# A change to a kernel

A Trainium2 kernel in raw Bass. Each change is traced through the code before it is run; then its result is given, and at the end why.

## The inputs

From the reference program:

~~~python
D_MODEL = 1024
BATCH = 1
SEQ = 1024
DEPTH = 1
DEC_BATCH = 8
DEC_SEQ = 16
PAST_LEN = 256
CHUNK = 64
HEAD_DIM = 64
D_MIX = D_MODEL
D_FOX = D_MIX // 4
H_FOX = D_FOX // HEAD_DIM
D_BAND = D_MIX // 4
H_BAND = D_BAND // HEAD_DIM
D_LRU = D_MIX // 2
LRU_BLOCKS = 8
LRU_BW = D_LRU // LRU_BLOCKS
LRU_CONV = 4
RGLRU_C = 8.0
BAND_PREV = 8
BAND_LEN = (BAND_PREV + 1) * CHUNK
BAND_KEEP = BAND_PREV * CHUNK
REL_CLIP = 128
N_REL = REL_CLIP + CHUNK
D_FF = 3 * D_MODEL
FFN_CONV = 3
FOX_QBLOCK = 128
RMS_EPS = 1e-6
NEG_INF = -1e30
ATTN_SCALE = HEAD_DIM ** -0.5
SPLIT_SIZES = (D_FOX, D_FOX, D_FOX, H_FOX, D_LRU, D_LRU, D_BAND, D_BAND, D_BAND)
N_IN = 3 * D_FOX + H_FOX + 2 * D_LRU + 3 * D_BAND
kernel_name = 'hybrid_streaming_encoder_step'
~~~

The reference program's inputs, by name, type and shape:

~~~text
x_prompt: float32 [1, 1024, 1024]
x_sample: float32 [8, 16, 1024]
cache_fox_k: float32 [1, 8, 256, 4, 64]
cache_fox_v: float32 [1, 8, 256, 4, 64]
cache_fox_logf: float32 [1, 8, 256, 4]
cache_band_k: float32 [1, 8, 256, 4, 64]
cache_band_v: float32 [1, 8, 256, 4, 64]
state_lru_h: float32 [1, 8, 512]
state_lru_conv: float32 [1, 8, 3, 512]
state_ffn_conv: float32 [1, 8, 2, 3072]
norm_g: float32 [1, 4, 1024]
w_in: float32 [1, 1024, 2564]
b_forget: float32 [1, 4]
lru_conv_w: float32 [1, 4, 512]
lru_conv_b: float32 [1, 512]
lru_wa: float32 [1, 8, 64, 64]
lru_ba: float32 [1, 512]
lru_wx: float32 [1, 8, 64, 64]
lru_bx: float32 [1, 512]
lru_lambda: float32 [1, 512]
rel_bias: float32 [1, 4, 192]
w_out: float32 [1, 1024, 1024]
w_up: float32 [1, 1024, 6144]
ffn_conv_w: float32 [1, 3, 3072]
ffn_conv_b: float32 [1, 3072]
w_down: float32 [1, 3072, 1024]
~~~

## The kernel

This version passes the check below. Parts that the changes do not touch are left out, as marked.

~~~python
import itertools
from contextlib import ExitStack
import concourse.bass as bass
from concourse import mybir
F32 = mybir.dt.float32
F32R = mybir.dt.float32r
BF16 = mybir.dt.bfloat16
ALU = mybir.AluOpType
ACT = mybir.ActivationFunctionType
AX = mybir.AxisListType
P = 128
D = 1024
KD = D // P
SEQ = 1024
NPT = SEQ // P
NS, TS = 8, 16
T = SEQ + NS * TS
NT = T // P
CW = T // 3
PAST = 256
CHUNK, HD = 64, 64
# ... lines 22 to 28 left out
PW = CW
HALF = SEQ // 2
HT = HALF // P
KH = KD // 2
# ... lines 33 to 36 left out
QS = -(HD ** -0.5)
# ... lines 38 to 40 left out
LH = LCONV - 1
LPAD = LH + SEQ + NS * (LH + TS)
LW = LPAD - LH
FH = FCONV - 1
# ... lines 45 to 57 left out
def unit_half(w, u, half):
    n = KD // 2 * (FVW if u == FV else DH)
    return w[:, 2048 * (u % 3) + half * n:2048 * (u % 3) + (half + 1) * n]
def unit_of(w, u):
    width = FVW if u == FV else DH
    return w[:, 2048 * (u % 3):2048 * (u % 3) + KD * width].rearrange("p (k c) -> p k c", k=KD)
MIX_OF_X = [0, 1, 6, 7]
def projection_outputs():
    outs = []
    for u, (kind, _) in enumerate(UNITS):
        first = {"x": 2 * (u - 1), "y": 2 * (u - 3)}.get(kind, 0)
        if kind != "bk":
            outs += [(kind, u, first + c) for c in range(3 if kind in KV else 2)]
    for j, after in enumerate(GATES_AFTER):
# ... lines 72 to 75 left out
OUTS = projection_outputs()
NO = len(OUTS)
# ... lines 78 to 80 left out
def attention_steps():
# ... lines 82 to 95 left out
    units = pairs_of("kf") + with_turns(among_fox, fox) + with_turns(among_band, band)
# ... lines 97 to 99 left out
STEPS = attention_steps()
NSTEP = len(STEPS)
NUNIT = NSTEP // 2
REAL = [n for n, st in enumerate(STEPS) if st[0][0] != "k"]
# ... lines 104 to 106 left out
KEY_TURNS = [n for n, st in enumerate(STEPS) if st[0] == "kt"]
FIRST = {kind: min(n for n in REAL if STEPS[n][0] == kind) for kind in ("pf", "sf", "pb", "sb")}
LAST = {kind: max(n for n in REAL if STEPS[n][0] == kind) for kind in ("pf", "sf", "pb", "sb")}
# ... lines 110 to 120 left out
def key_blocks(step):
    if step[0] == "pf":
        return 0, step[2] + 1
    first = max(0, step[2] - 4)
    return first, step[2] - first + 1
# ... lines 126 to 155 left out
B_CHAIN, B_P2, B_P3, B_S, B_P5, B_P4, B_ST = range(7)
FIRST_G1, FIRST_V1, FIRST_S, FIRST_G2, FIRST_V2 = 0, 1, 2, 3, 7
S1, S2, S4, GATE, S3, VAL, W11 = range(1, 8)
SUM1, SUM2, SUM4, SUM3 = range(1, 5)
def split_count(j, name):
    if isinstance(j, int) and j == 0:
# ... lines 162 to 167 stand in the diff
STATES_AT, STATE_ROWS_AT = range(4, 10), range(8, 14)
X1_BACK_AT = range(8, 8 + 2 * NT, 2)
LAST_STEPS = range(NSTEPS_D - 4, NSTEPS_D)
DOWN_STEPS = []
# ... lines 172 to 180 left out
        self.eng, self.sem, self.base, self.n = eng, sem, 0, 0
# ... lines 182 to 185 left out
def encoder_step(nc, i, o):
    with ExitStack() as ctx:
        def sb(name, shape, dt=F32, stack=ctx):
            return stack.enter_context(nc.sbuf_tensor(name, shape, dt))
        def sem(name):
            return ctx.enter_context(nc.semaphore(name))
# ... lines 192 to 199 left out
        with ExitStack() as s:
            act_hi = sb("act_hi", [P, KD, T], F32R, s)
            act_lo = sb("act_lo", [P, KD, T], F32R, s)
# ... lines 203 to 218 left out
        sb("region_a", [P, 2 * KD * T])
# ... lines 220 to 256 left out
        with ExitStack() as s:
            mix_r = sb("mix_r", [P, KD, T], F32R, s)
        mix = sb("mix", [P, KD, T])
# ... lines 260 to 274 left out
        with ExitStack() as s:
            sb("probs_gap", [P, 2 * 2048], F32, s)
            early_hi = sb("early_hi", [P, KD, P], F32R, s)
            early_lo = sb("early_lo", [P, KD, P], F32R, s)
# ... lines 279 to 301 left out
        PS = ctx.enter_context(nc.psum_tensor("PS", [P, 8, 512], F32))
# ... lines 303 to 305 left out
        rel_dram = nc.dram_tensor("rel_scratch", [P, H * 384], F32, kind="Internal")
        f_dram = nc.dram_tensor("f_scratch", [DFF, T], F32, kind="Internal").ap()
        kv_dram = {k + "_scr": nc.dram_tensor(k + "_scratch", [T, DH], F32, kind="Internal").ap() for k in ("bk", "bv")}
# ... lines 309 to 333 left out
        EPSC = 32
# ... lines 335 to 354 left out
        hi_ready = sem("hi_ready")
        lo_ready = sem("lo_ready")
        raw_loaded = [sem("raw_loaded0"), sem("raw_loaded1")]
        w_hi_ready = sem("w_hi_ready")
        w_lo_ready = sem("w_lo_ready")
# ... lines 360 to 365 stand in the diff
        decay_ready = sem("decay_ready")
        root_ready = sem("root_ready")
        lru_done = sem("lru_done")
        lam_exp = sem("lam_exp")
        lam_ready = sem("lam_ready")
# ... lines 371 to 400 left out
        scores_ready = sem("scores_ready")
        scores_used = [sem("scores_used0"), sem("scores_used1")]
# ... lines 403 to 481 left out
        def wait_fk_used(eng, t):
# ... lines 483 to 485 left out
            else:
                eng.wait_ge(out_used, j + 1)
# ... lines 488 to 491 left out
        def mix_parts(i):
            t = W_OUT_ORDER[i]
            cols = slice(t * P, (t + 1) * P)
            if i == 0:
                return mix[:, :, cols], early_hi[:, :, :], early_lo[:, :, :]
            return mix[:, :, cols], act_hi[:, :, cols], act_lo[:, :, cols]
        def ring(r, tiles, spare):
            assert COUNT[FIRST["pb"]] % 4 == 0 and NREAL % 4 == 0
            assert all(STEPS[n][0] == "pb" and STEPS[n][2] == 0 for n in REAL[NREAL - 4:])
# ... lines 501 to 515 left out
        def keys_of(n):
            st = STEPS[n]
            if st[0] == "kt":
                return kt_s[:, 2 * st[1]:2 * st[1] + 2, :, :].rearrange("p b t c -> p (b t c)"), 1024
            cols, w = (slice(0, SEQ), SEQ) if st[1] < 2 else (slice(SEQ, T), P)
            return (kt_f if st[0] == "kf" else kt_b)[:, st[1] % 2, cols], w
        def up_weight(name, part):
            if name == "s2":
                return mix_r[:, KH * part:KH * (part + 1), SEQ:T]
            if name[0] == "s":
                return s_split[:, ("s1", "s3", "s4").index(name), part, :, :]
# ... lines 527 to 545 left out
        def turned_y2(i):
            b0 = 6 if i == NT - 1 else 4
# ... lines 548 to 554 left out
        def first_keys(n):
            assert NO % 2 == 1 and STEPS[n] == ("kf", n)
            if n < 2:
                return PS[:, (6, 4)[n]:(8, 6)[n], :].rearrange("p b c -> p (b c)")
            return PS[:, 3, (n - 2) * P:(n - 1) * P]
        def turned_x(t):
            b0 = 6 - 2 * (t % 2)
# ... lines 562 to 564 left out
        def _(sp):
# ... lines 566 to 571 left out
            def load_half(r, dst, src):
                if r >= 2:
                    sp.wait_ge(w_lo_ready, r - 1)
                sp.dma_start(dst, src).then_inc(raw_loaded[r % 2], 16)
# ... lines 576 to 593 left out
            sp.wait_ge(out_done, NO)
# ... lines 595 to 632 left out
            def load_next_up(j):
                if isinstance(j, int) and j == 0:
                    sp.wait_ge(up_lo_ready, split_count(0, GATE))
# ... lines 636 to 638 left out
                sp.wait_ge(up_lo_ready, split_count(j, VAL))
# ... lines 640 to 648 left out
            def load_down(n):
                tiles, k = divmod(n, FT)
                if n == 0:
                    sp.wait_ge(up_lo_ready, split_count(FT - 1, GATE))
                    sp.wait_ge(sums_ready, sum_count(FT - 1, SUM3))
                elif n == 1:
                    sp.wait_ge(up_lo_ready, split_count(FT - 1, VAL))
# ... lines 656 to 685 left out
        def _(pool):
# ... lines 687 to 707 left out
            for slot, row, src in loads:
                pool.dma_start(chan_rows[row:row + src.shape[0], slot, :], src).then_inc(chan_loaded, 16)
            assert len(loads) == 12
            step(pool.memset(gate_w[:, :, :, :], 0.0))
            for k, name in enumerate(("lru_wa", "lru_wx")):
                src = i[name][0].rearrange("(j two) d e -> two d j e", two=2)
# ... lines 714 to 717 left out
            for s, lot in enumerate(STORES):
                pool.wait_ge(out_used, KV_OUTS[s] + 1)
                for name, t0, n, c in lot:
                    dst = kv_dram.get(name)
                    if dst is None:
                        dst = kv_out[name]
# ... lines 724 to 755 left out
            pool.wait_ge(out_done, last_output(NU - 2) + 1)
            pool.dma_start(cum_b[:, :, :], cum_dram.rearrange("(a h) c -> a h c", a=1).to_broadcast([P, H, SEQ]))\
                .then_inc(cum_loaded, 16)
            pool.wait_ge(out_done, NO)
# ... lines 760 to 766 left out
            pool.wait_ge(scores_ready, 4)
# ... lines 768 to 776 left out
            for b2 in range(2):
                for h in range(H):
                    src = bass.AP(rel_dram, 127 + h * 384, [[pitch - 1, TS], [1, P + TS]])
                    row = 64 * b2 + TS * h
                    pool.dma_start(band_bias_s[row:row + TS, P:SK], src).then_inc(rel_skewed, 16)
            def load_cache_k(name):
                src = i[name][0].rearrange("b (k p) h d -> p b k (h d)", p=P)
                for half, dst in enumerate((cache_k_low, cache_k_high)):
                    pool.dma_start(dst[:, :, :, :], src[:, 4 * half:4 * half + 4]).then_inc(cache_k_loaded, 16)
            def load_cache_v(name):
                src = i[name][0].rearrange("b (k p) h d -> p b k (h d)", p=P)
                for half in range(2):
                    pool.dma_start(cache_v[:, 4 * half:4 * half + 4, :, :], src[:, 4 * half:4 * half + 4])\
# ... lines 790 to 793 left out
            pool.wait_ge(scores_ready, KEY_TURNS[NS // 2 - 1] + 1)
# ... lines 795 to 797 left out
            def fourth_operand(i):
                t, n = W_OUT_ORDER[i] % HT, seconds_until(i + 1)
                pool.wait_ge(t_summed, n)
                left = mix[:, KH:KD, t * P:(t + 1) * P]
                pool.tensor_tensor(left, mix[:, KH:KD, HALF + t * P:HALF + (t + 1) * P], left, ALU.subtract)\
# ... lines 803 to 811 left out
            def first_sums(j):
                pool.wait_ge(up_gate_loaded, j * 16 + 16)
                pool.wait_ge(up_val_loaded, j * 16 + 16)
                if isinstance(j, int) and j == 1:
# ... lines 816 to 822 left out
            def last_sums(j):
                if isinstance(j, int) and j == 1:
# ... lines 825 to 829 left out
                if isinstance(j, int) and j == 1:
# ... lines 831 to 833 left out
                pool.wait_ge(up_lo_ready, split_count(j, GATE))
# ... lines 835 to 846 left out
        def _(act):
            step = Chain(act, act_step)
            def norm_hi(t):
                act.wait_ge(x_turned, t + 1)
                act.activation(act_hi[:, :, t * P:(t + 1) * P], turned_x(t), ACT.Copy).then_inc(hi_ready, 1)
            def split_hi(r, dst):
                act.wait_ge(raw_loaded[r % 2], 16 * (r // 2 + 1))
                act.activation(dst, raw_half(r), ACT.Copy).then_inc(w_hi_ready, 1)
            def split_unit_half(u, half):
                split_hi(2 * u + half, unit_half(w_hi_all, u, half))
            def take_fk(t):
# ... lines 858 to 862 left out
                else:
                    act.wait_ge(out_done, j + 1)
                act.activation(stage[:, j % 2, c, :], PS[:, t % 4, 0:DH], ACT.Copy)\
                   .then_inc(fk_used if c < 2 else out_used, 1)
            act.wait_ge(eps_ready, 1)
            act.activation(stat[:, TMP:TMP + 1], stat[:, EPSC:EPSC + 1], ACT.Sqrt)
            for t in range(NT):
# ... lines 870 to 875 left out
                act.activation(stat[:, RM0 + t:RM0 + t + 1], stat[:, SS0 + t:SS0 + t + 1], ACT.Sqrt,
                               scale=1.0 / D, bias=stat[:, EPSC:EPSC + 1]).then_inc(rms_ready, 1)
# ... lines 878 to 885 left out
            norm_hi(NT - 1)
            for t in range(NT - 3, NT):
                take_fk(t)
            def split_unit(u):
                if u >= 3:
# ... lines 891 to 896 stand in the diff
                banks = PS[:, 3 * (n % 2):3 * (n % 2) + 3, :]
                if n < NFK:
                    pass
                elif kind == "x":
                    act.wait_ge(out_done, n + 1)
                    act.activation(mix[:, MIX_OF_X[j], :].rearrange("p (b c) -> p b c", b=3), banks[:, :, 0:CW],
                                   ACT.Copy).then_inc(out_used, 1)
                    if j == 0:
                        act.wait_ge(chan_turned, 1)
                        act.activation(chan[:, 0:4, :].rearrange("p s c -> p (s c)"), PS[:, 6, :], ACT.Copy)\
                           .then_inc(chan_ready, 1)
                        act.activation(chan[:, 4:6, :].rearrange("p s c -> p (s c)"), PS[:, 7, 0:256], ACT.Copy)\
                           .then_inc(chan_ready, 1)
                        act.wait_ge(lam_exp, 1)
                        act.activation(stat[:, TMP + LT:TMP + 2 * LT], stat[:, TMP:TMP + LT], ACT.Exp, scale=-1.0)\
                           .then_inc(lam_exp_ready, 1)
                elif kind == "y":
                    act.wait_ge(out_done, n + 1)
                    act.activation(mix[:, 2 + j, :].rearrange("p (b c) -> p b c", b=3), banks[:, :, 0:CW],
                                   ACT.Gelu_apprx_tanh).then_inc(out_used, 1)
                elif kind in ("gate_r", "gate_i"):
# ... lines 918 to 921 left out
                    act.wait_ge(out_done, n + 1)
# ... lines 923 to 925 left out
                    act.activation((gate_r, gate_i)[g][:, :].rearrange("p (b c) -> p b c", b=3),
                                   banks[:, :, 0:LW // 3], ACT.Sigmoid, bias=lru_const(5 + g, j)).then_inc(out_used, 1)
                    if g:
                        act.wait_ge(out_used, n + 1)
                        if j == 0:
                            act.wait_ge(lam_ready, 2)
                        step(act.activation(xpad[:, 0:LW], gate_r[:, :], ACT.Tanh, scale=stat[:, SP4 + j:SP4 + j + 1]))
                        act.activation(gate_r[:, :], gate_r[:, :], ACT.Exp, scale=stat[:, SP8 + j:SP8 + j + 1])\
                           .then_inc(decay_ready, 1)
                        act.activation(xpad[:, 0:LW], xpad[:, 0:LW], ACT.Sqrt).then_inc(root_ready, 1)
                elif kind in KV:
                    act.wait_ge(out_done, n + 1)
                    for part in range(2 if kind == "bv" else 1):
                        if staged >= 2:
                            act.wait_ge(stage_stored[staged % 2], 16 * stores_until(staged % 2, staged - 2))
                        ins = act.activation(stage[:, staged % 2, :, :], banks[:, :, DH * part:DH * (part + 1)], ACT.Copy)
                        staged += 1
                    if kind == "fv":
                        ins = act.activation(logf[:, 3 * j:3 * j + 3, :], banks[:, :, DH:FVW], ACT.Copy)
# ... lines 945 to 950 stand in the diff
                    if kind == "fq" and j == 0:
                        act.wait_ge(state_turned, 1)
                        act.activation(state_rows[0:36, :], PS[0:36, 7, :], ACT.Copy).then_inc(rows_ready, 1)
                        act.wait_ge(fa_arg_ready, 1)
                        act.activation(stat[:, TMP + 72:TMP + 108], stat[:, TMP + 36:TMP + 72], ACT.Exp, scale=-1.0)\
# ... lines 956 to 959 left out
                if n + 1 == NO or OUTS[n + 1][0] not in ("gate_r", "gate_i"):
# ... lines 961 to 963 left out
            def widths(n):
                st = STEPS[n]
                return SK if st[0][0] == "s" else P * key_blocks(st)[1]
            def turned_back(r):
# ... lines 968 to 976 left out
                w = 3 * P if STEPS[n][0][0] == "s" else widths(n)
                act.activation(probs_t_of(r)[:, 0:w], PS[:, 4:6, :].rearrange("p b c -> p (b c)")[:, 0:w], ACT.Copy)\
                   .then_inc(probs_t_ready, 1)
            def exponent(n):
                r = COUNT[n]
                act.wait_ge(scores_used[n % 2], n // 2 + 1)
# ... lines 983 to 994 stand in the diff
            def out_split(q):
                if q == 0:
                    act.wait_ge(scores_ready, LAST["sb"] + 1)
                if q == 6:
# ... lines 999 to 1005 stand in the diff
                if is_real(m + 1):
                    exponent(2 * (m + 1) + 1)
                if is_real(m):
                    turned_back(COUNT[2 * m + 1])
                if is_real(m + 2):
                    exponent(2 * (m + 2))
                elif m + 2 < NUNIT:
                    take_keys(2 * (m + 2) + 1)
# ... lines 1014 to 1018 left out
            act.wait_ge(scores_ready, NSTEP)
# ... lines 1020 to 1024 left out
            def part_hi(source, dst):
                return act.activation(dst, source, ACT.Copy)
# ... lines 1027 to 1030 left out
            def gate_hi(j):
                act.wait_ge(up_gate_loaded, j * 16 + 16)
                part_hi(raw[:, 0, :], up_w[:, 0, :]).then_inc(up_hi_ready, 1)
# ... lines 1034 to 1041 left out
            def h2_half(i):
# ... lines 1043 to 1045 left out
                if t < NPT:
                    k0, k1 = (0, KD) if not is_second(i) else (KH, KD) if is_left(t) else (0, KH)
                    act.activation(mix[:, k0:k1, c0:c0 + P], turned[:, k0:k1, :], ACT.Copy).then_inc(h2_kept, 1)
                act.activation(act_hi[:, :, c0:c0 + P], turned, ACT.Copy).then_inc(h2_hi, 1)
            def down_hi(n):
                if n >= 4:
                    act.wait_ge(step_done, n - 3)
                elif n == 0:
                    act.wait_ge(p5_done, FT - 1)
                elif n == 2:
                    act.wait_ge(p7_done, FT - 1)
                elif n == 3:
                    act.wait_ge(s_done, FT)
                act.wait_ge(dw_loaded[n % 2], 16 * (n // 2 + 1))
                act.activation(down_weight(n, 0), raw[:, n % 2, :], ACT.Copy).then_inc(dw_hi_ready, 1)
                act.wait_ge(f_loaded[n % 2], 16 * (n // 2 + 1))
                act.activation(f_split[:, n % 4, 0, :], f_loaded_into(n), ACT.Copy).then_inc(f_hi_ready, 1)
            def take_bank(done, count, bank, out, copied):
                act.wait_ge(done, count)
                act.activation(out, PS[:, bank, :], ACT.Copy).then_inc(copied, 1)
            gate_left, gate_right = gate_pad[:, FH:FH + HALF], gate_pad[:, FH + HALF:FH + SEQ]
            val_left, val_right = val_sum[:, 0:HALF], val_sum[:, HALF:SEQ]
            def sample_rows(j, bank):
                act.wait_ge(s_done, j + 1)
                if not (isinstance(j, int) and j == 0):
                    act.wait_ge(s_turned, j)
                act.activation(s_rows[:, :], PS[:, bank, 0:2 * P], ACT.Copy).then_inc(s_taken, 1)
            def sample_gate(j):
                act.wait_ge(s_turned, j + 1)
                act.activation(gate_pad[:, FH + SEQ:].rearrange("p (b c) -> p b c", b=NS)[:, :, FH:],
                               PS[:, B_ST, 0:P].rearrange("p (b c) -> p b c", b=NS), ACT.Copy).then_inc(gate_evac, 1)
            def up_tile(j, first=False, last=False):
                if first:
# ... lines 1079 to 1082 left out
                if first:
                    act.wait_ge(fconv_ready, 1)
                else:
                    gelu(j - 1)
                take_bank(p1_done, j, B_CHAIN, gate_left, p1_copied)
                if first:
                    sum_hi(1, "s3", SUM3)
                    t_operand_hi("t3")
# ... lines 1091 to 1104 stand in the diff
                sample_gate(j)
                if last:
                    down_hi(1)
                    gelu(j)
                else:
# ... lines 1110 to 1113 left out
            for t in range(NT):
# ... lines 1115 to 1123 left out
                if t == NT - 1:
                    gate_hi(0)
                step(act.activation(x1[:, :], PS[:, s0:s0 + 2, :].rearrange("p b c -> p (b c)"), ACT.Square,
                                    accum_out=stat[:, SS1 + t:SS1 + t + 1]))
                act.activation(stat[:, SS1 + t:SS1 + t + 1], stat[:, SS1 + t:SS1 + t + 1], ACT.Sqrt, scale=1.0 / D,
# ... lines 1129 to 1137 left out
                act.activation(stat[:, SS2 + t:SS2 + t + 1], stat[:, SS2 + t:SS2 + t + 1], ACT.Sqrt, scale=1.0 / D,
                               bias=stat[:, EPSC:EPSC + 1]).then_inc(x1_sq, 1)
            h2_half(NT - 1)
            sample_rows(0, FIRST_S)
# ... lines 1142 to 1147 left out
            gate_hi(1)
# ... lines 1149 to 1152 left out
            up_tile(1, first=True)
# ... lines 1154 to 1156 left out
            def ffn_rows_out(c):
                act.wait_ge(ffn_turned, c + 1)
                act.activation(ffn_rows[0:18, c * 512:(c + 1) * 512], PS[0:18, 6 + c % 2, :], ACT.Copy)\
                   .then_inc(ffn_rows_ready, 1)
            def square_out(t):
# ... lines 1162 to 1166 left out
                b0 = down_banks(t)
                step(act.activation(square3[:, :], PS[:, b0:b0 + 2, :].rearrange("p b c -> p (b c)"), ACT.Square,
                                    accum_out=stat[:, SS3 + t:SS3 + t + 1]))
                act.activation(stat[:, SS3 + t:SS3 + t + 1], stat[:, SS3 + t:SS3 + t + 1], ACT.Sqrt, scale=1.0 / D,
# ... lines 1171 to 1187 left out
            act.activation(stat[:, SS3 + NT - 1:SS3 + NT], stat[:, SS3 + NT - 1:SS3 + NT], ACT.Sqrt, scale=1.0 / D,
                           bias=stat[:, SS3 + NT:SS3 + NT + 1]).then_inc(f_sq, 1)
        @block.vector
        def _(dve):
# ... lines 1192 to 1238 left out
            def lru_conv(j):
                x = mix[:, MIX_OF_X[j], :]
                dve.wait_ge(out_used, OUTS.index(("x", 1 + j // 2, j)) + 1)
# ... lines 1242 to 1256 left out
            def lru_scan(j):
# ... lines 1258 to 1266 left out
                first = SEQ + LH
                y = mix[:, 2 + j, :]
                dve.wait_ge(out_used, OUTS.index(("y", 3 + j // 2, j)) + 1)
                dve.tensor_tensor(y[:, 0:SEQ], y[:, 0:SEQ], xconv[:, 0:SEQ], ALU.mult)
                ys_ = y[:, SEQ:T].rearrange("p (b c) -> p b c", b=NS)
                last = first + (NS - 1) * pitch
                dve.tensor_tensor(ys_[:, 0:NS - 1, :], ys_[:, 0:NS - 1, :],
                                  xconv[:, first:last].rearrange("p (b c) -> p b c", c=pitch)[:, :, 0:TS], ALU.mult)
                dve.tensor_tensor(ys_[:, NS - 1, :], ys_[:, NS - 1, :], xconv[:, last:last + TS], ALU.mult)
                dve.tensor_copy(lru_state[:, j, 0:1], xconv[:, SEQ - 1:SEQ])
                dve.tensor_copy(lru_state[:, j, 1:9], xconv[:, first + TS - 1:last + TS:pitch]).then_inc(lru_done, 1)
# ... lines 1278 to 1297 left out
            dve.wait_ge(out_used, OUTS.index(("fv", FV, 2)) + 1)
# ... lines 1299 to 1316 left out
            def spread_queries(tile0):
                dve.wait_ge(q_blocks_zero, 1)
                for h in range(H):
                    t, rows = h // 2, slice(64 * (h % 2), 64 * (h % 2) + 64)
                    last = dve.tensor_copy(q_blocks[rows, :, t, TS * h:TS * (h + 1)],
                                           mix[rows, tile0 + t, SEQ:T].rearrange("p (b c) -> p b c", b=NS))
# ... lines 1323 to 1348 left out
                step(dve.tensor_scalar(band_bias_s[:, P:SK], band_bias_s[:, P:SK], -1.0, None, ALU.mult))
                step(dve.tensor_copy(band_bias_s[:, 0:P], band_bias_s[:, P:P + 1].to_broadcast([P, P])))
            def take_scores(n):
                st, s = STEPS[n], n % 2
                src = PS[:, 2 * s:2 * s + 2, :].rearrange("p b c -> p (b c)")
# ... lines 1354 to 1359 stand in the diff
                    dst, w = keys_of(n)
                    dve.tensor_copy(dst, src[:, 0:w]).then_inc(scores_used[0], 1)
                    return
                r = COUNT[n]
                if r == 0:
# ... lines 1365 to 1367 left out
                elif st[0] == "sb":
                    w, bias = SK, band_bias_s[:, :]
                elif st[0] == "pf":
# ... lines 1371 to 1377 left out
                dve.tensor_tensor_reduce(out=probs_of(r)[:, 0:w], in0=src[:, 0:w], in1=bias, scale=1.0, scalar=START,
                                         op0=ALU.add, op1=ALU.min,
                                         accum_out=stat[:, RMIN + r % 4:RMIN + r % 4 + 1]).then_inc(scores_used[s], 1)
            def normalise(r):
                st, s, p_r = STEPS[REAL[r]], r % 2, probs_of(r)
# ... lines 1383 to 1396 left out
            def take_output(v):
                st, bank = STEPS[REAL[2 * v]], 6 + v % 2
                dve.wait_ge(att_out, v + 1)
                if st[0][0] == "s":
                    tile0 = 0 if st[0] == "sf" else 6
                    c0 = SEQ + 2 * TS * st[1]
                    dve.tensor_copy(
                        mix[:, tile0:tile0 + 2, c0:c0 + 4 * TS].rearrange("p t (s x) -> p s t x", s=2),
                        PS[:, bank, 0:P].rearrange("p (s t x) -> p s t x", s=2, t=2)).then_inc(att_out_used, 1)
                else:
                    hp, q = st[1] // 2, st[2]
                    dve.tensor_copy(mix[:, (0 if st[0] == "pf" else 6) + hp, q * P:(q + 1) * P],
                                    PS[:, bank, 0:P]).then_inc(att_out_used, 1)
            def mix_lo(i):
# ... lines 1411 to 1417 stand in the diff
                if is_real(m + 1):
                    normalise(COUNT[2 * (m + 1)])
                if m + 2 < NUNIT:
                    take_scores(2 * (m + 2))
                if is_real(m + 2):
# ... lines 1423 to 1449 left out
            def gate_lo(j):
                dve.wait_ge(up_hi_ready, split_count(j, GATE))
                subtract(up_w[:, 1, :], raw[:, 0, :], up_w[:, 0, :]).then_inc(up_lo_ready, 1)
            def val_lo(j):
                dve.wait_ge(up_hi_ready, split_count(j, VAL))
# ... lines 1455 to 1466 left out
            def token_sums(i):
# ... lines 1468 to 1470 left out
                left = mix[:, 0:KH, t * P:(t + 1) * P]
                right = mix[:, 0:KH, HALF + t * P:HALF + (t + 1) * P]
                low = mix[:, KH:KD, HALF + t * P:HALF + (t + 1) * P]
# ... lines 1474 to 1478 left out
                else:
                    step(dve.tensor_tensor(left, turned[:, 0:KH, :], left, ALU.subtract))
                    dve.tensor_tensor(low, turned[:, KH:KD, :], left, ALU.subtract)
                    dve.tensor_tensor(right, turned[:, KH:KD, :], right, ALU.subtract).then_inc(t_summed, 1)
            for t in range(NT):
# ... lines 1484 to 1487 left out
                if t == NT - 1:
                    gate_lo(0)
# ... lines 1490 to 1510 left out
            def down_lo(n):
                dve.wait_ge(dw_hi_ready, n + 1)
                subtract(down_weight(n, 1), raw[:, n % 2, :], down_weight(n, 0)).then_inc(down_lo_ready, 1)
                dve.wait_ge(f_hi_ready, n + 1)
                subtract(f_split[:, n % 4, 1, :], f_loaded_into(n), f_split[:, n % 4, 0, :]).then_inc(down_lo_ready, 1)
# ... lines 1516 to 1525 left out
            def right_rest(j):
                dve.wait_ge(p3_done, j)
                dve.wait_ge(right_summed, j)
                dve.tensor_tensor(gate_right, gate_right, PS[:, B_P3, :], ALU.add).then_inc(gate_summed, 1)
# ... lines 1530 to 1536 left out
            def convolve(j):
                dve.wait_ge(gate_evac, j + 1)
                if isinstance(j, int) and j == 0:
# ... lines 1540 to 1553 left out
            def make_f(j):
                dve.wait_ge(gelu_ready, j + 1)
                if isinstance(j, int) and j == 0:
# ... lines 1557 to 1561 left out
                first = SEQ + FH
                dve.tensor_tensor(f_out[:, SEQ:T - TS].rearrange("p (b c) -> p b c", c=TS),
                                  PS[:, B_ST, P:2 * P - TS].rearrange("p (b c) -> p b c", c=TS),
                                  gate_conv[:, first:first + (NS - 1) * fpitch]
# ... lines 1566 to 1570 left out
            def up_tile(j, first=False, last=False):
                if not first:
                    val_sums(j - 1)
                val_lo(j)
                if first:
                    sum_lo(1, "s3", S3, SUM3)
                    t_operand_lo("t3", 3)
                else:
                    dve.wait_ge(f_stored, j * 16 - 16)
                make_f(j - 1)
                history(j)
                left_sum(j)
# ... lines 1583 to 1597 stand in the diff
            token_sums(NT - 2)
            h2_low(NT - 1)
            token_sums(NT - 1)
            dve.memset(gate_pad[:, 0:FH], 0.0)
            history(0)
            sum_lo(1, "s1", S1, SUM2)
            dve.wait_ge(t4_ready, HT)
            sum_lo(1, "s2", S2, SUM4)
            gate_lo(1)
# ... lines 1607 to 1609 left out
            sum_lo(1, "s4", S4, SUM4)
            up_tile(1, first=True)
# ... lines 1612 to 1620 left out
            down_lo(1)
            def finish(t):
                dve.wait_ge(f_sq, t + 1)
                inv, b0 = stat[:, SS3 + t:SS3 + t + 1], down_banks(t)
# ... lines 1625 to 1628 left out
                for cols in last_columns(t):
                    w = cols.stop - cols.start
                    ins = dve.scalar_tensor_tensor(
                        y_tmp[:, t % 2, cols],
                        PS[:, b0 + cols.start // 512:b0 + cols.stop // 512, :].rearrange("p b c -> p (b c)"), inv,
# ... lines 1634 to 1638 left out
            for n in range(NSTEPS_D):
# ... lines 1640 to 1644 left out
                if n >= 2:
                    down_lo(n)
# ... lines 1647 to 1653 left out
        def _(pe):
# ... lines 1655 to 1658 left out
            def channels_out(banks, w, width=P, chunks=range(3), passes=range(3)):
                for n in passes:
                    wp, ap = ((0, 0), (0, 1), (1, 0))[n]
                    for k in range(KD):
# ... lines 1663 to 1669 stand in the diff
                pe.wait_ge(y_ready, t + 1)
                if t >= 2:
                    pe.wait_ge(lo_ready, t - 1)
                for k in range(KD):
                    last = turn(turned_x(t)[:, k, :], y_in[:, t % 2, k * P:(k + 1) * P])
                last.then_inc(x_turned, 1)
            def fk_tile(t):
# ... lines 1677 to 1681 left out
                for m, (ap, wp) in enumerate(((0, 0), (0, 1), (1, 0))):
                    for k in range(KD):
                        last = pe.matmul(bank_cols(t % 4, DH), acts[ap][:, k, t * P:(t + 1) * P], w0[wp][:, k, :],
                                         start=(m == 0 and k == 0), stop=(m == 2 and k == KD - 1))
                last.then_inc(fk_done if t % 3 < 2 else out_done, 1)
            def first_fk(half, m):
                ap, wp = ((0, 0), (0, 1), (1, 0))[m]
                for k in range(4 * half, 4 * half + 4):
                    last = pe.matmul(bank_cols(0, DH), acts[ap][:, k, 0:P],
                                     unit_of((w_hi_all, w_lo_all)[wp], 0)[:, k, :],
                                     start=(half == 0 and m == 0 and k == 0), stop=(half == 1 and m == 1 and k == KD - 1))
# ... lines 1693 to 1717 left out
            def turn_first_keys():
                pe.wait_ge(out_used, NO - 1)
                pe.wait_ge(cache_cum_ready, 2)
                pe.wait_ge(k_loaded, 32)
                for n in range(4):
                    for b, c in enumerate(range(NPT) if n < 2 else [NPT]):
                        last = turn(first_keys(n)[:, b * P:(b + 1) * P], k_rows[:, c, (n % 2) * P:(n % 2 + 1) * P])
                    last.then_inc(scores_ready, 1)
            seen = {0}
            w_units = [unit_of(w, 0) for w in (w_hi_all, w_lo_all)]
            for n, (kind, u, j) in enumerate(OUTS):
                if n < NFK:
                    continue
                b0 = 3 * (n % 2)
                if n == NFK:
                    wait_fk_used(pe, 7)
                pe.wait_ge(out_used, n - 1)
                if u is not None and u not in seen:
                    seen.add(u)
                    pe.wait_ge(w_lo_ready, 2 * u + 2)
                    w_units = [unit_of(w, u) for w in (w_hi_all, w_lo_all)]
# ... lines 1739 to 1747 stand in the diff
                    for m, (ap, wp) in enumerate(((0, 0), (0, 1), (1, 0))):
                        for k in range(KD):
                            for c in range(3):
                                t = 3 * j + c
                                width = {"fk": DH, "fv": FVW, "bv": 2 * DH}[kind]
                                moving = w_units[wp][:, k, :, :] if kind == "bv" else w_units[wp][:, k, :]
                                last = pe.matmul(bank_cols(b0 + c, width), acts[ap][:, k, t * P:(t + 1) * P],
                                                 moving, start=(m == 0 and k == 0), stop=(m == 2 and k == KD - 1))
                elif kind in ("gate_r", "gate_i"):
                    pe.wait_ge(conv_ready, j + 1)
                    pe.wait_ge(gate_w_loaded, 64)
                    for c in range(3):
                        last = pe.matmul(bank_cols(b0 + c, LW // 3), gate_w[:, int(kind == "gate_i"), j, :],
                                         xconv[:, c * (LW // 3):(c + 1) * (LW // 3)], start=True, stop=True)
                last.then_inc(out_done, 1)
# ... lines 1763 to 1781 left out
            def turn_keys(n):
                st, s = STEPS[n], n % 2
                pe.wait_ge(scores_used[s], n // 2)
                if STEPS[n] == ("kb", 0):
# ... lines 1786 to 1803 left out
                last.then_inc(scores_ready, 1)
            def prompt_scores(m):
                kind, h, q = STEPS[2 * m]
                fox, t = kind == "pf", h // 2
                kt, tile = (kt_f, t) if fox else (kt_b, 6 + t)
                k0, nk = key_blocks(STEPS[2 * m])
                chunks = [(b, min(4, nk - 4 * b)) for b in range((nk + 3) // 4)]
                for s in range(2):
                    pe.wait_ge(scores_used[s], m)
                    if fox:
                        b, n_b = chunks[-1]
                        pe.matmul(PS[:, 2 * s + b, (n_b - 1) * P:n_b * P], ident_b[:, :], cmask_b[:, :],
                                  start=True, stop=True)
                for b, n_b in chunks:
                    masked = fox and b == len(chunks) - 1
                    c0 = (k0 + 4 * b) * P
                    for s in range(2):
                        rows = slice(64 * s, 64 * s + 64)
                        last = pe.matmul(PS[:, 2 * s + b, 0:n_b * P], mix[rows, tile, q * P:(q + 1) * P],
                                         kt[rows, t, c0:c0 + n_b * P], start=not masked, stop=True,
                                         skip_group_check=masked)
                        if b == len(chunks) - 1:
                            last.then_inc(scores_ready, 1)
            def sample_scores(n):
                st, s = STEPS[n], n % 2
                fox, p = st[0] == "sf", st[1]
                kt = kt_f if fox else kt_b
                pe.wait_ge(scores_used[s], n // 2)
# ... lines 1832 to 1848 left out
                last.then_inc(scores_ready, 1)
            def scores(m):
                kind = STEPS[2 * m][0]
                if kind[0] == "p":
                    prompt_scores(m)
                elif kind[0] == "s":
# ... lines 1855 to 1859 left out
            def turn_probs(r):
                st = STEPS[REAL[r]]
# ... lines 1862 to 1868 left out
            def values(v):
                n = REAL[2 * v]
                st, bank = STEPS[n], 6 + v % 2
# ... lines 1872 to 1892 left out
                else:
                    new = v_f if st[0] == "sf" else v_b
                    for s in range(2):
                        turned = probs_t_of(2 * v + s)
                        new_probs = turned[:, 2 * P:3 * P].rearrange("p (b h c) -> p b h c", b=2, h=H)
                        for t in range(2):
                            c0 = 64 * s + 32 * t
                            for b2 in range(2):
                                b = 2 * (st[1] + s) + b2
                                for k in range(2):
                                    for g in range(2):
                                        col = k * P + 64 * b2 + TS * (2 * t + g)
                                        pe.matmul(PS[64 * g:64 * g + 64, bank, c0 + TS * b2:c0 + TS * (b2 + 1)],
                                                  cache_v[:, b, k, t * P + HD * g:t * P + HD * (g + 1)],
                                                  turned[:, col:col + TS], start=(s, t, b2, k) == (0, 0, 0, 0),
                                                  stop=False, skip_group_check=True)
                            for g in range(2):
                                last = pe.matmul(PS[64 * g:64 * g + 64, bank, c0:c0 + 2 * TS],
                                                 new[:, NPT, t * P + HD * g:t * P + HD * (g + 1)],
                                                 new_probs[:, :, 2 * t + g, :], start=False, stop=True,
                                                 skip_group_check=True)
# ... lines 1914 to 1917 left out
            def early_product(n):
                for piece in range(early_done[0], early_done[0] + n):
# ... lines 1920 to 1922 left out
                    if piece == 6:
                        pe.wait_ge(scores_used[0], NUNIT)
# ... lines 1925 to 1935 left out
            pe.wait_ge(out_used, NO)
# ... lines 1937 to 1976 left out
            def product(bank, weight, moving, start=True, stop=True):
                for m, (wp, xp) in enumerate(((0, 0), (0, 1), (1, 0))):
                    for k in range(KH):
                        last = pe.matmul(PS[:, bank, :], up_weight(weight, wp)[:, k, :], moving(xp)[:, k, :],
                                         start=start and m == 0 and k == 0, stop=stop and m == 2 and k == KH - 1,
                                         skip_group_check=bank == B_CHAIN)
# ... lines 1983 to 1999 left out
            def up_tile(j, first=False):
                pe.wait_ge(up_lo_ready, split_count(j, GATE))
# ... lines 2002 to 2018 left out
                if first:
                    pe.wait_ge(up_lo_ready, split_count(1, S4))
                product(B_P3, "s4", h2_block(KH, HALF)).then_inc(p3_done, 1)
                pe.wait_ge(up_lo_ready, split_count(j, VAL))
                sample_product(B_S)
                pe.wait_ge(u2_copied, j)
                if first:
                    pe.wait_ge(up_lo_ready, split_count(1, S3))
# ... lines 2027 to 2036 left out
            pe.wait_ge(up_lo_ready, split_count(0, GATE))
            product(FIRST_G1, "w12", h2_block(KH, 0), start=False).then_inc(g1_done, 1)
            pe.wait_ge(up_lo_ready, split_count(0, VAL))
# ... lines 2040 to 2135 left out
~~~

## The check

Each version is built for the chip and then run in the instruction-level simulator with its race detector on. The run must end, and the outputs must be finite and agree with the reference within bounds. A version can fail by a data race, a semaphore race, a deadlock, NaN or inf, wrong values, a read of memory that it has not written, or a refusal by the build. The simulator fills memory that was never written with NaN and refuses most reads of bytes that still belong to an earlier tile.

## Change 1, to the kernel above

~~~diff
--- before.py
+++ after.py
@@ -162,6 +162,8 @@
         return {W11: 1, GATE: 2, VAL: 3}[name]
     if isinstance(j, int) and j == 1:
         return 3 + {S1: 1, S2: 2, GATE: 3, S4: 4, VAL: 5, S3: 6}[name]
+    if isinstance(j, int) and j == 2:
+        return 9 + {GATE: 1, S1: 2, S2: 3, S4: 4, S3: 5, VAL: 6}[name]
     return j * 6 + (name - 3)
 def sum_count(j, n):
     return j * 4 + (n - 4)
@@ -360,6 +362,8 @@
         gate_w_loaded = sem("gate_w_loaded")
         out_done = sem("out_done")
         out_used = sem("out_used")
+        act_hi_free = sem("act_hi_free")
+        last_chunks = sem("last_chunks")
         conv_ready = sem("conv_ready")
         fk_done = sem("fk_done")
         fk_used = sem("fk_used")
@@ -891,6 +895,14 @@
                     act.wait_ge(out_done, last_output(u - 3) + 1)
                 for half in range(2):
                     split_unit_half(u, half)
+            def take_keys(n):
+                dst, w = keys_of(n)
+                act.wait_ge(scores_ready, n + 1)
+                if n == 1:
+                    act.wait_ge(act_hi_free, 1)
+                src = first_keys(n) if STEPS[n][0] == "kf" else PS[:, 2:4, :].rearrange("p b c -> p (b c)")[:, 0:w]
+                act.activation(dst, src, ACT.Copy)\
+                   .then_inc(scores_used[1], 1)
             split_unit(2)
             staged, pending = NFK, []
             for n, (kind, u, j) in enumerate(OUTS):
@@ -945,6 +957,15 @@
                     ins.then_inc(out_used, 1)
                 elif kind in ("fq", "bq"):
                     act.wait_ge(conv_ready, LT)
+                    if n == NO - 1:
+                        take_keys(1)
+                        for c in range(2):
+                            act.wait_ge(last_chunks, c + 1)
+                            act.activation(mix[:, 7, c * CW:(c + 1) * CW], banks[:, c, 0:CW], ACT.Copy, scale=QS)
+                        act.wait_ge(out_done, NO)
+                        act.activation(mix[:, 7, 2 * CW:3 * CW], banks[:, 2, 0:CW], ACT.Copy, scale=QS)\
+                           .then_inc(out_used, 1)
+                        continue
                     act.wait_ge(out_done, n + 1)
                     act.activation(mix[:, (0 if kind == "fq" else 6) + j, :].rearrange("p (b c) -> p b c", b=3),
                                    banks[:, :, 0:CW], ACT.Copy, scale=QS).then_inc(out_used, 1)
@@ -983,12 +1004,6 @@
                 p_r = probs_of(r)[:, 0:widths(n)]
                 act.activation(p_r, p_r, ACT.Exp, scale=-1.0, bias=stat[:, RMIN + r % 4:RMIN + r % 4 + 1],
                                accum_out=stat[:, RSUM + r % 4:RSUM + r % 4 + 1]).then_inc(exp_ready, 1)
-            def take_keys(n):
-                dst, w = keys_of(n)
-                act.wait_ge(scores_ready, n + 1)
-                src = first_keys(n) if STEPS[n][0] == "kf" else PS[:, 2:4, :].rearrange("p b c -> p (b c)")[:, 0:w]
-                act.activation(dst, src, ACT.Copy)\
-                   .then_inc(scores_used[1], 1)
             def mix_hi(i):
                 source, hi, _ = mix_parts(i)
                 act.activation(hi, source, ACT.Copy).then_inc(hi_ready, 1)
@@ -999,7 +1014,6 @@
                     act.wait_ge(probs_turned, NREAL - 4)
                 split_hi(R_OUT + q, out_half((w_hi, wx_hi), q))
             assert not is_real(0) and not is_real(1)
-            take_keys(1)
             for m in range(NUNIT):
                 if is_real(m):
                     turned_back(COUNT[2 * m])
@@ -1091,14 +1105,18 @@
                     t_operand_hi("t4")
                     gelu(0)
                 take_bank(p6_done, j, B_CHAIN, gate_right, u2_copied)
+                if first:
+                    sample_rows(j, B_S)
+                    gate_hi(j + 1)
                 if not last:
                     sum_hi(j + 1, "s1", SUM1)
                     sum_hi(j + 1, "s2", SUM2)
                     sum_hi(j + 1, "s4", SUM4)
-                sample_rows(j, B_S)
+                if not first:
+                    sample_rows(j, B_S)
                 if last:
                     down_hi(0)
-                else:
+                elif not first:
                     gate_hi(j + 1)
                 act.wait_ge(f_ready, j)
                 take_bank(p7_done, j, B_CHAIN, val_right, u3_copied)
@@ -1354,6 +1372,8 @@
                 dve.wait_ge(scores_ready, n + 1)
                 if st[0] == "kf":
                     dst, _ = keys_of(n)
+                    if n == 2:
+                        dve.wait_ge(scores_ready, 4)
                     dve.tensor_copy(dst, first_keys(n)).then_inc(scores_used[s], 1)
                     return
                 if st[0][0] == "k":
@@ -1411,7 +1431,7 @@
                 source, hi, lo = mix_parts(i)
                 dve.wait_ge(hi_ready, NT + i + 1)
                 subtract(lo, source, hi).then_inc(lo_ready, 1)
-            dve.wait_ge(out_done, NO)
+            dve.wait_ge(act_hi_free, 1)
             for n in (0, 2, 3):
                 take_scores(n)
             for m in range(NUNIT):
@@ -1583,15 +1603,20 @@
                 if first:
                     t_operand_lo("t4", 4)
                 right_sum(j)
+                if first:
+                    right_rest(j)
+                    gate_lo(j + 1)
                 if not last:
                     sum_lo(j + 1, "s1", S1, SUM2)
-                right_rest(j)
+                if not first:
+                    right_rest(j)
                 if not last:
                     sum_lo(j + 1, "s2", S2, SUM4)
                     sum_lo(j + 1, "s4", S4, SUM4)
+                if last:
+                    down_lo(0)
+                elif not first:
                     gate_lo(j + 1)
-                else:
-                    down_lo(0)
                 convolve(j)
                 if not last:
                     sum_lo(j + 1, "s3", S3, SUM3)
@@ -1663,7 +1688,8 @@
                         for c in chunks:
                             last = pe.matmul(PS[0:width, banks + c, 0:CW], w(wp, k),
                                              acts[ap][:, k, c * CW:(c + 1) * CW],
-                                             start=(n == 0 and k == 0), stop=(n == 2 and k == KD - 1))
+                                             start=(n == 0 and k == 0), stop=(n == passes[-1] != 0 and k == KD - 1),
+                                             skip_group_check=len(passes) < 3)
                 return last
             pe.wait_ge(consts_ready, 2)
             def turn_x(t):
@@ -1739,9 +1765,12 @@
                     if kind == "bv":
                         w_units = [w[:, 0:4096].rearrange("p (s k c) -> p k s c", s=2, k=KD) for w in (w_hi_all, w_lo_all)]
                 if (kind, j) == ("bq", 1):
-                    channels_out(b0, lambda part, k: w_units[part][:, k, P:2 * P], passes=(0, 1))
+                    channels_out(b0, lambda part, k: w_units[part][:, k, P:2 * P], passes=(0, 2)).then_inc(act_hi_free, 1)
                     turn_first_keys()
-                    last = channels_out(b0, lambda part, k: w_units[part][:, k, P:2 * P], passes=(2,))
+                    for c in range(3):
+                        last = channels_out(b0, lambda part, k: w_units[part][:, k, P:2 * P], chunks=(c,), passes=(1,))
+                        if c < 2:
+                            last.then_inc(last_chunks, 1)
                 elif kind in ("x", "y", "fq", "bq"):
                     last = channels_out(b0, lambda part, k: w_units[part][:, k, (j % 2) * P:(j % 2 + 1) * P])
                 elif kind in KV:
~~~

### Trace

1. Diff in order, without judgement.
   - `split_count` gets a case for integer j == 2 (order GATE, S1, S2, S4, S3, VAL).
   - Two semaphores are added, `act_hi_free` and `last_chunks`.
   - `take_keys` moves up and, for n == 1, waits on `act_hi_free`.
   - ACT's branch for the last output calls `take_keys(1)`, then evacuates banks 0, 1 and 2 separately into `mix[:, 7]`, then `continue`s.
   - The old `take_keys(1)` before the attention loop goes.
   - ACT `up_tile(first)` issues `sample_rows(1)` and `gate_hi(2)` before the s1, s2, s4 splits.
   - DVE adds `scores_ready >= 4` for n == 2 and replaces `out_done >= NO` by `act_hi_free >= 1`.
   - DVE `up_tile(first)` moves `right_rest` and `gate_lo(2)` up.
   - PE's `channels_out` changes `stop` and `skip_group_check`. The last output runs passes (0, 2), then the key turns, then pass 1 chunk by chunk.

2. Does the split accumulation of the last output stay correct? Pass tuples (wp, ap) are 0: (0,0), 1: (0,1), 2: (1,0). First call: `start` at n = 0, k = 0 in each of banks 0..2 (NO is odd, so n = NO-1 is even and b0 = 0). `stop` is `n == 2 and k == 7`. Second calls: passes (1,), `start` false, `stop` at k = 7. For `range(3)`, `passes[-1]` is 2, as before. The three products are the same set, so the sum is complete. Continuing after a stop is covered by `skip_group_check=len(passes) < 3`. On the chip, the Trainium skill's PSUM page says `last_mm` has no observable effect and a later matmul without `first_mm` adds where the bit is set. Key turns go to banks 6-7, 4-5 and 3, never 0..2, so their clearing of bits cannot reach this sum. Closed.

3. Is `act_hi` really free at the increment? It rides on the last matmul of pass 2 (k = 7, c = 2). The TensorE page states that matmuls complete in program order. Remaining pass 1 has ap = 1, so it reads `act_lo` and hi weights only. The early writers are `kt_f` writes for n = 0, 2, 3 on DVE and n = 1 on ACT. The alias layout of `kt_f` is left out; before the change `act_lo` was last read before the turns and `act_hi` was the operand still in use, which fits `kt_f` lying over `act_hi`. The printed lines give no contrary evidence.

4. Banks of the key turns against early readers. n = 0: DVE reads banks 6-7 after `scores_ready >= 1` while PE writes 4-5 and 3: different banks. n = 1: ACT reads 4-5 after count 2 while PE writes 3: different. n = 2 and n = 3 share bank 3, columns 0:128 and 128:256. Could DVE read n = 2 while PE turns n = 3 there? The added `dve.wait_ge(scores_ready, 4)` comes before the copy. Pass 1 then touches banks 0..2 only. Closed by that line.

5. Chunk evacuation. PE increments `last_chunks` to 1 after bank 0, to 2 after bank 1, and `out_done` to NO after bank 2. ACT waits 1, 2, NO and reads banks 0, 1, 2. While bank 0 is read, PE writes 1 or 2. Destination columns are 0:384, 384:768, 768:1152, exactly T = 1152. One `out_used` increment on the third copy; ACT is strict FIFO, so count NO covers all three. `conv_ready >= LT` still precedes the overwrite of tile 7.

6. Does this chain deadlock? The turns wait for `out_used >= NO-1`, which ACT gave with the preceding output, and for `cache_cum_ready` and `k_loaded`, which were already needed before the old final pass. ACT then waits `scores_ready >= 2` and `act_hi_free >= 1`; PE reaches both without ACT's help. PE's final pass waits for nobody. No cycle.

7. What does `continue` skip? Among other lines, the test beginning `if n + 1 == NO or ...` and its body, left out. `pending` is evidently its work. The output at NO-2 is followed by a `bq`, so its own test is true and flushes. Unit u+3 does not exist for the last unit. No printed line shows lost work.

8. DVE without `out_done >= NO`: after n = 0, 2, 3 the next take is step 4, needing `scores_ready >= 5`. PE gets there only after `pe.wait_ge(out_used, NO)`, so every later DVE write in attention remains ordered. `scores_used[1]` gets increments from ACT n = 1 and DVE n = 3; PE's first wait on it, for n = 5, is 5//2 = 2, so both are needed. No wait can be met by either one alone.

9. `split_count` for tile 2: GATE 10, S1 11, S2 12, S4 13, S3 14, VAL 15. Tile 1 ends at 3+6 = 9. ACT's order in tile 1 is gate_hi(2), s1, s2, s4; DVE's is gate_lo, s1, s2, s4, then s3. Both match. VAL comes at the top of tile 2: 15. The general formula gives S1 10, S2 11, S4 12, GATE 13, S3 14, VAL 15.

10. Does PE in tile 2 miss the s weights, since its waits for S4 and S3 exist only under `first`? With an integer 2, GATE would be 10 and s1, s2, s4 would be uncovered. The loop calls are left out, but the repeated `isinstance(j, int)` tests show a body traced with a non-integer j. Then the first wait is 2*6+1 = 13, which under the new order is S4, the fourth split: GATE, S1, S2 and S4 are all complete. S3 at 14 and VAL at 15 agree in both orders. Closed, provided tile 2 belongs to that runtime loop.

11. Overwriting `up_w[:, 0]` by gate_hi(2): it still follows `sample_rows(1)`, whose `s_done >= 2` follows `sample_product(B_S)`. The moved s splits did not supply that order. `gate_lo(2)` waits for up_hi_ready 10, so it follows too. Pool's `last_sums(2)` waits 10 or 13; either includes the gate's low part having read `raw[:, 0]`. Its writes are left out.

12. Stall in tile 1? DVE: `right_rest(1)` needs p3_done 1, then gate_lo(2) needs ACT, which needs s_done 2. PE reaches s_done after P3 and VAL (count 8, made at the top of DVE's tile). PE's S3 wait of 9 was also served there. Gate load 48 was already required by tile 2's sums. ACT takes the sample rows earlier, which only helps PE's turn. No cycle in the printed lines.

13. Forecast: no fault follows. The riskiest access is PE's read of tile 2's s weights, closed by the runtime-index count 13; next is bank 3, closed by `scores_ready >= 4`. Residual doubt lies in the omitted loop headers and aliases.

Verdict before the run: it passes the check (chance of passing: 81 in 100).

### Result

The version passed the check. It also gave the right result on a Trainium2 chip.

## Why change 1 passed

A near version failed with a data race:

~~~text
PsumBankConflict: PSUM bank conflict (core 0): DVE READ(PS) and the earlier PE WRITE(PS) both use PSUM bank 3, partitions 0-31, and nothing orders them: the earlier instruction is PE instruction #1623 and engine DVE is only synchronized with PE instructions through #1622.
Prior Instruction I-5559 :  PE Matmult out=[dt.float32@PS_set+1664:[[4096, 128], [1, 128]]] in=[dt.float32@ident_set:[[128, 128], [1, 128]], dt.float32@k_rows_set+2176:[[2304, 128], [1, 128]]] start_tensor_calc=True stop_tensor_calc=True is_transpose=True tile_size=(128, 128) tile_position=(0, 0)  update:S[scores_ready]++1
[cut]
~~~

From that version to this one:

~~~diff
--- before.py
+++ after.py
@@ -1373,4 +1373,6 @@
                 if st[0] == "kf":
                     dst, _ = keys_of(n)
+                    if n == 2:
+                        dve.wait_ge(scores_ready, 4)
                     dve.tensor_copy(dst, first_keys(n)).then_inc(scores_used[s], 1)
                     return
~~~

The easiest place to break is PSUM bank 3. `first_keys(2)` and `first_keys(3)` both lie there, in columns 0:128 and 128:256. The old `dve.wait_ge(out_done, NO)` came after a final PE pass, so it also covered all four key turns. The change replaces it with `act_hi_free`, which PE raises before `turn_first_keys()`. On the ordinary `scores_ready` wait of 3, DVE could then read turn 2's result while PE writes turn 3's.

The near version's message shows this. The PE write is at PS+1664 = 3*512+128, so bank 3, column 128. Its `k_rows` offset 2176 = 8*256+128 is the sample chunk of the second head pair, turn 3. DVE was ordered only through #1622, likely turn 2's matmul, and the conflict is with #1623. `dve.wait_ge(scores_ready, 4)` orders both copies after it. The rule is by bank and partition group, not by column: the message reports it and the PSUM page states it for the chip.

The other key copies are safe. Turn 0 uses banks 6-7 and turn 1 uses banks 4-5, while the remaining pass writes only banks 0 to 2. There ACT reads bank c only after `last_chunks` c+1, or `out_done` NO for the last.

In the FFN, if tile 2 is traced with a runtime index (the loop header is left out), PE's first wait is 13. That count covers GATE, S1, S2 and S4 in the new order, and S3 and VAL keep 14 and 15.

The trace in hindsight. Step 4 decided it: it asked about a read of turn 2 against the write of turn 3 in one bank, and closed it with the right line. Step 3 (`kt_f` lying over `act_hi`), step 7 (`pending` is "evidently its work") and step 10 (tile 2 in a runtime loop) rested on left-out lines. The simulator pass shows no race or wrong value from these on that run, and the separate chip run gave the right result. The near run confirms only step 4's hazard. Step 9's counts recompute: tile 2 is 10 to 15 in both orders, with GATE at 10 in the new order and 13 in the general formula.

To carry over. When an early wait replaces one that came after a whole run of PE writes, check each reader against later PE writes to the same PSUM bank and partitions, even where the columns are disjoint.
